# A change to a kernel

A Trainium2 kernel in raw Bass. Each change is traced through the code before it is run; then its result is given, and at the end why.

## The inputs

From the reference program:

~~~python
D_MODEL = 2048
BATCH = 1
SEQ = 256
DEPTH = 1
CHUNK = 64
N_META = 16
Q_BLOCK = 128
N_BRANCH = 2
BRANCH_WIDTH = D_MODEL // 2
HD_A = 128
H_A = BRANCH_WIDTH // HD_A
KV_A = H_A // 2
ROT_A = HD_A // 4
H_IDX = D_MODEL // 128
D_IDX = 64
ROT_IDX = D_IDX // 4
TOPK_MAX = 256
DK_B = 128
H_B = BRANCH_WIDTH // DK_B
DV_B = BRANCH_WIDTH // H_B
ROPE_THETA = 500000.0
EPS = 1e-6
SPLIT_SIZES = (H_A * HD_A, KV_A * HD_A, KV_A * HD_A, BRANCH_WIDTH,
               H_IDX * D_IDX, D_IDX, H_IDX,
               H_B * DK_B, H_B * DK_B, H_B * DV_B, BRANCH_WIDTH,
               N_BRANCH * D_MODEL)
N_IN = sum(SPLIT_SIZES)
GRID_W = 64
HEAD_DIM = 128
N_Q_HEADS = 8
N_KV_HEADS = 2
Q_PER_KV = N_Q_HEADS // N_KV_HEADS
ATTN_W = N_Q_HEADS * HEAD_DIM
KV_W = N_KV_HEADS * HEAD_DIM
ROPE_THETA_2 = 10000.0
HYENA_W = D_MODEL - ATTN_W
HYENA_GROUPS = 8
HYENA_ORDER = 2
SHORT_TAPS = 3
FILTER_EMB = 33
FILTER_HIDDEN = 64
DECAY_TARGET = 1e-2
FAST_DECAY_PCT = 0.3
def setup_inputs(seed=0):
    out = dict(first_inputs(seed))
    for name, value in second_inputs(seed + 1).items():
        if name != "x":
            out[name + "_2"] = value
    return out
def setup_inputs(seed=0):
    import zlib
    import numpy as np
    out = dict(_drawn_inputs(seed))
    spreads = {}
    factors = {'hgrn_lb_logits': 8.0,
     'norm_g': 3.246,
     'q_norm_g': 8.0,
     'k_norm_g': 8.0,
     'idx_k_norm_g': 5.973,
     'hgrn_out_norm_g': 17.35,
     'b_gate_2': 64.0,
     'hy_conv_b_2': 52.792,
     'flt_b1_2': 64.0,
     'flt_b2_2': 64.0,
     'flt_b3_2': 64.0,
     'flt_freq_2': 64.0,
     'q_norm_g_2': 37.091,
     'k_norm_g_2': 28.661,
     'mix_norm_g_2': 2.901,
     'flt_w1_2': 8.0,
     'flt_w2_2': 8.0,
     'flt_w3_2': 8.0,
     'flt_w4_2': 8.0,
     'ffn_norm_g_2': 8.0}
    for name, (base, spread) in spreads.items():
        noise = np.random.default_rng([zlib.crc32(name.encode()), seed]).standard_normal(out[name].shape)
        drawn = base * np.exp(spread * noise) if base else spread * noise
        out[name] = __import__('jax').numpy.asarray(drawn.astype(out[name].dtype))
    for name, factor in factors.items():
        out[name] = (out[name] * factor).astype(out[name].dtype)
    return out
~~~

## The kernel

This version passes the check below. Parts that the changes do not touch are left out, as marked.

~~~python
import math
from contextlib import ExitStack
import numpy as np
import concourse.bass as bass
from concourse import mybir
F32 = mybir.dt.float32
F32R = mybir.dt.float32r
I32 = mybir.dt.int32
ALU = mybir.AluOpType
ACT = mybir.ActivationFunctionType
AX_X = mybir.AxisListType.X
P = 128
D = 2048
T = 256
NT = T // P
# ... lines 16 to 46 left out
def hybrid_layers(nc, a, out):
    ctx = ExitStack()
    with ctx:
# ... lines 50 to 65 left out
        ident = place("ident", [P, P])
# ... lines 67 to 204 left out
        p2 = at("p2", [P, 2, 2, T], F32, d0 + 46 * KB)
# ... lines 206 to 229 left out
        ps = [ctx.enter_context(nc.psum_tensor(f"ps{i}", [P, W], F32)) for i in range(8)]
# ... lines 231 to 253 left out
        half_done = sem("half_done")
# ... lines 255 to 302 left out
        prob_turned = sem("prob_turned")
# ... lines 304 to 331 left out
        p2_ready = sem("p2_ready")
# ... lines 333 to 391 left out
        Q_PROJ2 = Q_OUT1 + 4
# ... lines 393 to 397 left out
        Q_P2 = Q_PROJ2 + len(CHUNKS2)
        GATE_QUAD = [Q_PROJ2 + N_U + c if c < 4 else Q_P2 + 2 + c - 4 for c in range(8)]
# ... lines 400 to 421 left out
        KWT_AT = KW_AT + 4
        KI_AT = KWT_AT + 3
        KIT_AT = KI_AT + 4
        QI_AT = [13, 8 * CHUNK_OF[C_QI + W] + KEEP + 1]
        H_BANK = [2 + k % 6 for k in range(KT)]
        IDX_AT = QI_AT[1] + 7
        IDX_UNITS = [(0, list(range(e + 6 * u, min(e + 6 * u + 6, HI), 2))) for u in range(3) for e in range(2)] \
            + [(1, [h]) for h in range(HI)]
        QA_AT = [8 * CHUNK_OF[C_QA + i * W] + KEEP + 2 for i in range(2)]
        QT_AT = [QA_AT[0] + 3, QA_AT[0] + 5, QA_AT[1] + 3, QA_AT[1] + 7]
        FM_KEEP, FM_TURN, FM_COPY = 3, 5, 7
        RSB_AT = 12
        TAB_AT = 22
        QT_BANK = [5, 5, 5, 5]
        KA_AT = 8 * CHUNK_OF[C_KA] + 7 + FM_COPY + 4
        KT_AT = [KA_AT + 6, KA_AT + 8, KA_AT + 8, KA_AT + 9]
        KT_BANK = [5, 6, 7, 5]
        TOP_AT = [QA_AT[1] + 3, IDX_AT + len(IDX_UNITS) + 2]
        TOP_PER = [1, 1]
        ATT_AT = KT_AT[3] + 3
        ATT_BANK = [2, 6, 7, 5]
        ZA_AT = 8 * CHUNK_OF[C_ZA + W] + KEEP + 2
        OA_AT = ATT_AT + 2 * (NT * HA - 1) + 9
        ZB_AT = max(OA_AT + 2, 8 * CHUNK_OF[C_ZB + W] + KEEP + 1)
        PITCH = [2, 3]
        HG_AT = [8 * CHUNK_OF[C_FB] + KEEP + 1]
        HG_END = [HG_AT[0] + 8 + LEVELS * PITCH[0]]
        HG_AT.append(HG_END[0] + 8)
        HG_END.append(HG_AT[1] + 8 + LEVELS * PITCH[1])
        assert HG_AT[0] >= ZB_AT + 4 and TOP_AT[1] + 8 < ATT_AT + 2 * HA and HG_END[1] + 10 <= 8 * Q_P1
        B0 = 8 * Q_P1
        YT = [(B0 - 3, 2), (B0 - 3, 5), (B0 - 1, 6), (B0 - 1, 7), (B0 + 2, 1), (B0 + 2, 4), (B0 + 4, 1), (B0 + 4, 4)]
        FW_AT = 8 * Q_P1 + 7
        SIN_AT = [FW_AT + 4, FW_AT + 7, FW_AT + 10]
        TAPS_AT = [8 * Q_OUT1 + 4, 8 * Q_OUT1 + 7]
        ABS_AT = TAPS_AT[1] + 4
        SUM_AT = ABS_AT + 2
        SPEC_AT = SUM_AT + 6
        OUT_BANK, SPEC_BANK = [2, 5, 6, 7], [5, 6, 7]
        QN2_AT = [12, 20]
        KN2_AT = 28
        QT2_AT = [17, 25]
        KT2_AT = 33
        ATT2_AT = 36
        ATT2_BANK = [2, 5, 6]
        U_AT = [8 * (3 + v // 2) + 4 * (v % 2) + 3 + FM_KEEP for v in range(12)]
        ROW2_AT = 8
        Z_AT = U_AT[7] + 3
        ZT_AT = Z_AT + 2
        ZT_BANK = [7, 6, 2, 5]
        ZS_AT = [67, 68, 75, 79]
        ZS_BANK = [(2, 5), (6, 7), (2, 5), (2, 5)]
# ... lines 474 to 479 stand in the diff
            [(O1 - 8, 0), (O1 - 7, 1), (O1 - 5, 0), (O1 - 4, 1), (O1 - 3, 3), (O1 - 2, 4), (O1 + 3, 3), (O1 + 3, 4)],
            [(O1 + 21, 2), (O1 + 24, 2), (O1 + 27, 2), (O1 + 29, 5), (O1 + 30, 2), (O1 + 31, 6), (S2 + 3, 6), (S2 + 3, 7)],
            [(O2 - 14, 0), (O2 - 13, 0), (O2 - 12, 0), (O2 - 11, 0), (O2 - 8, 0), (O2 - 6, 0), (O2 - 1, 0), (O2 + 1, 0)],
            [(O2 + 11, 6), (O2 + 12, 7), (O2 + 19, 6), (O2 + 20, 7), (O2 + 27, 6), (O2 + 28, 7), (FF + 1, 2), (FF + 1, 7)],
        ]
        STAT2_AT = [S2 + 6, FF + 6]
        def turned_operand(e):
            def part(w):
                if e in (1, 2):
                    return [x1t[:, w // 2, i, 2 * (w % 2):2 * (w % 2) + 2, :] for i in range(2)]
                return [x[:, 2 * w:2 * w + 2, :] for x in (hf_hi, hf_lo)]
            return part
        def half_blocks(x, lev, which=1):
            n = 2 ** (lev - 1)
            if len(x.shape) == 3:
                return x.rearrange("p i (k s n) -> p i k s n", s=2, n=n)[:, :, :, which, :]
            return x.rearrange("p (k s n) -> p k s n", s=2, n=n)[:, :, which, :]
        def unit_heads_before(u):
            return sum(len(heads) for _b, heads in IDX_UNITS[:u])
        def tile_rows(w, r0, rows, cols):
            return w[r0:r0 + rows, cols].rearrange("(k p) n -> p k n", p=P)
        @block.sync
        def _(sp):
            def load_x(c):
                cols = slice(c * W, (c + 1) * W)
                for b in range(NT):
                    sp.dma_start(xt[:, b, cols], a["x"][0][b * P:(b + 1) * P, cols]).then_inc(x_in[c], 16)
            def load_unit(q, s, src, width=W, first=False):
                if not first:
                    sp.wait_ge(split_lo, 8 * q + 2 * s - 6)
                dst = raw[:, s, :, 0:width]
                if len(src.shape) == 2:
                    dst = dst.rearrange("p k n -> p (k n)")
                sp.dma_start(dst, src).then_inc(raw_in[s], 16)
            def load_cols(q, w, cols, width=W, first=False):
                for s in range(4):
                    load_unit(q, s, tile_rows(w, s * W, W, cols), width, first)
            def load_branches(q, w0, w1, cols):
                for s in range(4):
                    load_unit(q, s, tile_rows((w0, w1)[s // 2], (s % 2) * W, W, cols))
            first_cols = slice(CHUNKS[0][0], CHUNKS[0][0] + W)
            sp.dma_start(ident[:, :], a["c_ident"]).then_inc(first_in, 16)
            load_x(0)
            sp.dma_start(raw[:, 0, 0:2, :], tile_rows(w_in, 0, 2 * P, first_cols)).then_inc(raw_first, 16)
            load_x(1)
            sp.dma_start(raw[:, 0, 2:4, :], tile_rows(w_in, 2 * P, 2 * P, first_cols)).then_inc(raw_in[0], 16)
            load_unit(0, 1, tile_rows(w_in, W, W, first_cols), first=True)
            for s in (2, 3):
                load_x(s)
                load_unit(0, s, tile_rows(w_in, s * W, W, first_cols), first=True)
            sp.dma_start(kw_raw[:, :, :], tile_rows(w_in, 0, D, slice(C_KI, C_KI + DI + HI))).then_inc(kw_in, 16)
            def load_halves(q, w, c0):
# ... lines 532 to 559 left out
            for n in range(N_U):
                if n >= 3:
                    load_halves(Q_PROJ2 + n, a["w_in_2"][0], CHUNKS2[n])
                    continue
                load_cols(Q_PROJ2 + n, a["w_in_2"][0], slice(CHUNKS2[n], CHUNKS2[n] + W))
# ... lines 565 to 699 left out
        def _(act):
# ... lines 701 to 766 left out
            def keep_chunk(n):
# ... lines 768 to 780 left out
                else:
                    func = ACT.Sigmoid
                    i, j = divmod((c0 - C_GATES) // W, D // W)
# ... lines 784 to 836 left out
            def attention_step(g):
# ... lines 838 to 864 left out
                i, r = divmod(g - ATT_AT - 3, 2)
                if r == 0 and 0 <= i < NT * HA:
                    nk = TM - P if i < HA else TM
                    act.wait_ge(logit_max, i + 1)
                    if i >= 2:
                        act.wait_ge(prob_turned, i - 1)
                    act.activation(prob[:, i % 2, 0:nk], logit[:, i % 2, 0:nk], ACT.Exp, bias=sm[:, 0, i % 4:i % 4 + 1],
                                   accum_out=sm[:, 1, i % 4:i % 4 + 1]).then_inc(prob_ready, 1)
                i, r = divmod(g - ATT_AT - 5, 2)
                if r == 0 and 0 <= i < NT * HA:
                    bank = ATT_BANK[i % 4]
                    act.wait_ge(prob_turned, i + 1)
# ... lines 877 to 985 left out
            def filter_step(g):
# ... lines 987 to 994 left out
                i, r = divmod(g - SPEC_AT - 2, 2)
# ... lines 996 to 1019 left out
            def keep_u(n):
                act.wait_ge(half_done, 8 * (Q_PROJ2 + n) + 8)
# ... lines 1022 to 1027 left out
            def attention2_step(g):
# ... lines 1029 to 1047 left out
                i, r = divmod(g - ATT2_AT - 7, 3)
                if r == 0 and 0 <= i < 8:
                    b, h = i // 4, 2 * (i % 4)
                    act.wait_ge(o_prod, base_i + i + 1)
                    act.activation(ya_hi[:, h:h + 2, b * P:(b + 1) * P],
                                   ps[ATT2_BANK[i % 3]][:, 0:2 * P].rearrange("p (h t) -> p h t", t=P),
                                   ACT.Copy).then_inc(ya_hi_kept, 1)
                i, r = divmod(g - ATT2_AT - 5, 3)
                if r == 0 and 0 <= i < 8:
                    act.wait_ge(prob_turned, base_i + i + 1)
                    if i >= 2:
                        act.wait_ge(o_prod, base_i + i - 1)
                    keep_bank(pt2[:, i % 2, :, :, :].rearrange("p h k n -> p (h k n)"),
                              ATT2_BANK[i % 3]).then_inc(pt_kept, 1)
                i, r = divmod(g - ATT2_AT - 2, 3)
                if r == 0 and 0 <= i < 8:
                    act.wait_ge(logit_max, base_i + i + 1)
                    if i >= 2:
                        act.wait_ge(prob_turned, base_i + i - 1)
                    b, h = i // 4, 2 * (i % 4)
                    for x in range(2):
                        c = 2 * (i % 2) + x
                        ins = act.activation(p2[:, i % 2, x, :], ps[ATT2_BANK[i % 3]][:, x * T:(x + 1) * T], ACT.Exp,
# ... lines 1071 to 1073 left out
            def hyena_step(g):
# ... lines 1075 to 1098 left out
                for i in range(4):
                    if g == ZS_AT[i] + 2:
# ... lines 1101 to 1104 left out
                for r in range(4):
                    if g == YH_AT[r] + 5:
# ... lines 1107 to 1109 left out
            for n in range(Q_OUT2 - Q_PROJ2):
                for h in range(8):
                    split_half(Q_PROJ2 + n, h)
# ... lines 1113 to 1118 left out
                    if h == 2 and Q_PROJ2 + n - 1 in GATE_QUAD:
                        c = GATE_QUAD.index(Q_PROJ2 + n - 1)
# ... lines 1121 to 1173 left out
        def _(dve):
# ... lines 1175 to 1364 left out
            def softmax_step(g):
                i, r = divmod(g - ATT_AT - 8, 2)
# ... lines 1367 to 1373 left out
                i, r = divmod(g - ATT_AT - 3, 2)
# ... lines 1375 to 1404 left out
            def hgrn_step(g, half):
# ... lines 1406 to 1429 left out
                lev, r = divmod(e - 8, pitch)
# ... lines 1431 to 1498 left out
            def branch_step(g):
# ... lines 1500 to 1534 left out
                if g == RSB_AT - 1:
                    dve.memset(onesq[:, :], 1.0)
                    dve.tensor_scalar(dg[:, 0:META], ident[:, 0:META], rx[:, 2:3], None, ALU.mult)
                    for b in range(NT):
                        ins = dve.tensor_scalar(dg[:, META + b * P:META + (b + 1) * P], ident[:, :], rx[:, b:b + 1],
# ... lines 1540 to 1634 left out
            def filter_step(g):
# ... lines 1636 to 1679 left out
                i, r = divmod(g - SPEC_AT - 2, 2)
# ... lines 1681 to 1745 left out
            def attention2_step(g):
# ... lines 1747 to 1766 left out
                i, r = divmod(g - ATT2_AT - 7, 3)
                if r == 0 and 0 <= i < 8:
                    b, h = i // 4, 2 * (i % 4)
                    dve.wait_ge(ya_hi_kept, i + 1)
                    dve.tensor_tensor(ya_lo[:, h:h + 2, b * P:(b + 1) * P],
                                      ps[ATT2_BANK[i % 3]][:, 0:2 * P].rearrange("p (h t) -> p h t", t=P),
                                      ya_hi[:, h:h + 2, b * P:(b + 1) * P].bitcast(F32),
                                      ALU.subtract).then_inc(ya_lo_kept, 1)
                i, r = divmod(g - ATT2_AT - 3, 3)
                if r == 0 and 0 <= i < 8:
# ... lines 1777 to 1779 left out
                    dve.tensor_tensor(p2[:, i % 2, :, :], p2[:, i % 2, :, :],
                                      sm[:, 2, c].unsqueeze(2).broadcast_to([P, 2, T]), ALU.mult).then_inc(p2_ready, 1)
                i, r = divmod(g - ATT2_AT - 2, 3)
                if r == 0 and 0 <= i < 8:
                    c = slice(2 * (i % 2), 2 * (i % 2) + 2)
                    dve.wait_ge(logit_prod, base_i + i + 1)
                    link(dve.tensor_reduce(sm[:, 2, c], ps[ATT2_BANK[i % 3]][:, :].rearrange("p (h t) -> p h t", t=T),
# ... lines 1787 to 1790 left out
            def hyena_step(g):
                if g == ROW2_AT:
                    dve.memset(onesm[:, :], 1.0)
                    for b in range(NT):
                        ins = dve.tensor_scalar(dgm[:, b * P:(b + 1) * P], ident[:, :], rx[:, b:b + 1], None, ALU.mult)
# ... lines 1796 to 1800 left out
                for v, e in enumerate(U_AT):
                    if g == e:
                        m, half = v // 2, v % 2
                        dve.wait_ge(half_done, 8 * (Q_PROJ2 + 3 + m) + 4 * half + 4)
# ... lines 1805 to 1860 left out
                for r in range(4):
                    if g == YH_AT[r] + 4:
# ... lines 1863 to 1879 left out
                    if g == YH_AT[r] + 6:
# ... lines 1881 to 1908 left out
            for n in range(Q_OUT2 - Q_PROJ2):
                q = Q_PROJ2 + n
# ... lines 1911 to 1953 left out
            def ffn(n, first, second=False, last=False):
# ... lines 1955 to 1963 left out
                for h in range(8):
                    split_half(Q_FFN + 1 + 2 * n, h)
                    if first and h == 0:
                        dve.memset(onesq2[:, :], 1.0)
                        for b in range(NT):
                            ins = dve.tensor_scalar(dg2[:, b * P:(b + 1) * P], ident[:, :], rx[:, b:b + 1], None, ALU.mult)
                        ins.then_inc(dg_ready, 1)
                    if first and h == 3:
                        dve.wait_ge(rsb_prod, 3)
                        dve.tensor_copy(rsb[:, 0:T], ps[7][:, 0:T]).then_inc(rsb_kept, 1)
                        dve.wait_ge(rsb_kept, 3)
                    if h == (5 if first else 3):
                        scale_gate(n)
                    if h == (7 if first else 5):
                        gate_product(n)
                    if last and h in (5, 6):
                        rest_hid(h - 5, h - 5)
            def rest_hid(k, par):
                dve.wait_ge(hs_hi, k + 1)
                dve.tensor_tensor(st_lo[:, par, :, :], hid[:, bass.ds(k * 4, 4), :],
                                  st_hi[:, par, :, :].bitcast(F32), ALU.subtract).then_inc(hs_lo, 1)
            ffn(0, True)
            ffn(1, False, True)
            with dve.Fori(2, D_FF // W - 1) as n:
                ffn(n, False)
            ffn(D_FF // W - 1, False, False, True)
            for h in range(8):
                split_half(Q_DOWN, h)
                if h == 2:
                    up_product(D_FF // W - 1)
            with dve.Fori(0, (FKT // 4 - 3) // 2) as i:
                for p in range(2):
                    for h in range(8):
                        split_half(Q_DOWN + 1 + p + 2 * i, h)
                        if h == 3:
                            rest_hid(2 * i + 2 + p, p)
            for h in range(8):
                split_half(Q_DOWN + FKT // 4 - 2, h)
                if h == 3:
                    rest_hid(FKT // 4 - 1, 0)
            for h in range(8):
                split_half(Q_DOWN + FKT // 4 - 1, h)
            for j in range(4):
                if j == 0:
                    dve.wait_ge(half_done, 8 * (Q_DOWN + FKT // 4) - 4)
                for b in range(NT):
                    if j >= 2:
                        dve.wait_ge(tail_done, NT * (j - 2) + b + 1)
                    cols = x1[:, b, j * W:(j + 1) * W]
                    dve.tensor_tensor(cols, cols, ps[4 * b + j][:, :], ALU.add).then_inc(final_ready, 1)
        @block.tensor
        def _(pe):
            def product(dst, left, w_h, w_l, first, last):
                hi, lo = left
# ... lines 2018 to 2023 stand in the diff
            def by_tile(q, h, k0, moving, dsts, last):
                pe.wait_ge(split_hi, 8 * q + h + 1)
                for e in range(4):
                    for x in range(2):
                        w_h = w_hi[:, h % 4, e // 2, (e % 2) * T + x * P:(e % 2) * T + (x + 1) * P]
                        for i, part in enumerate(moving(k0 + e)):
                            pe.matmul(dsts[x], w_h, part, start=(k0 + e == 0 and i == 0), stop=False)
                pe.wait_ge(split_lo, 8 * q + h + 1)
                for e in range(4):
                    for x in range(2):
                        w_l = w_lo[:, h % 4, e // 2, (e % 2) * T + x * P:(e % 2) * T + (x + 1) * P]
                        ins = pe.matmul(dsts[x], w_l, moving(k0 + e)[0], start=False, stop=(k0 + e == last))
                ins.then_inc(half_done, 1)
            def turn_step(g):
                for e, src in enumerate((merged, x1, merged2, x1)):
                    for w, (at_slot, bank) in enumerate(TURNS[e]):
                        if g == at_slot and e != 2:
                            if e % 2 == 0:
                                pe.wait_ge(br_kept, 4 * (e // 2) + w // 2 + 1)
                            else:
                                pe.wait_ge(x1_ready, 4 * (e // 2) + w // 2 + 1)
                            if e == 0:
                                pe.wait_ge(gate_sig, 2 if w >= 4 else 1)
                            if e == 1:
                                pe.wait_ge(inv_kept, 1)
                                if w >= 3:
                                    pe.wait_ge(f_done, 4)
                            if e == 3:
                                pe.wait_ge(br_half, 16)
                            held = [v for v in range(w) if TURNS[e][v][1] == bank]
                            if held:
                                pe.wait_ge(turn_lo, 8 * e + held[-1] + 1)
                            for x in range(2):
                                for b in range(NT):
                                    c = (2 * w + x) * P
                                    ins = pe.transpose(ps[bank][:, x * T + b * P:x * T + (b + 1) * P],
                                                       src[:, b, c:c + P], ident[:, :])
                            ins.then_inc(turn_done, 1)
            def turned(e, h):
                pe.wait_ge(turn_lo, 8 * e + h + 1)
            def x1_tile(k, i):
                cols = slice(i * P, (i + 1) * P)
                return x1t[:, k // 4, 0, k % 4, cols], x1t[:, k // 4, 1, k % 4, cols]
            def chunk(q, halves, left, dsts, width=W, step=None, new=None, fresh=False):
                n = 2 * len(halves)
                for x, h in enumerate(halves):
                    if new is not None:
                        turned(new, h)
                    if fresh:
                        pe.wait_ge(y_lo_kept, max(h + 1, 2))
                    first_step = isinstance(q, int) and q == 0 and h == 0
                    if isinstance(q, int) and q == 0 and h:
# ... lines 2076 to 2114 left out
            def turn_units(g):
                for n in FM_BACK:
                    c0 = CHUNKS[n][0]
                    for u in range(4):
                        if g == 8 * n + 3 + 4 * (u // 2) + FM_TURN + 2 * (u % 2):
# ... lines 2120 to 2127 left out
                            if c0 == C_VA:
                                for b, (k, n_k) in enumerate(KEYS):
                                    ins = pe.transpose(ps[2][0:n_k, b * P:(b + 1) * P], src[:, k:k + n_k], ident[:, :])
                                ins.then_inc(fm_turned, 1)
                                continue
                            pe.transpose(ps[2][0:META, 0:P], src[:, 0:META], ident[:, :])
                            for b in range(NT):
                                ins = pe.transpose(ps[2][:, (b + 1) * P:(b + 2) * P],
                                                   src[:, META + b * P:META + (b + 1) * P], ident[:, :])
# ... lines 2137 to 2146 left out
            def turn_h(k):
# ... lines 2148 to 2152 left out
                for b in range(NT):
                    ins = pe.transpose(bank[:, b * P:(b + 1) * P], xt[:, b, k * P:(k + 1) * P], ident[:, :])
# ... lines 2155 to 2158 left out
            pe.transpose(ps[1][:, 0:KT], stage_a[0:KT, :], ident[0:KT, 0:KT]).then_inc(vec_turned, 1)
# ... lines 2160 to 2164 left out
            def attention_step(g):
                if g == KIT_AT:
                    pe.wait_ge(ki_ready, 1)
                    pe.transpose(ps[2][:, 0:META], ki2[0:META, NT, :, :].rearrange("p c d -> p (c d)"),
                                 ident[0:META, 0:META])
                    for b in range(NT):
                        ins = pe.transpose(ps[2][:, META + b * P:META + (b + 1) * P],
                                           ki2[:, b, :, :].rearrange("p c d -> p (c d)"), ident[:, :])
                    ins.then_inc(ki_turned, 1)
                for x in range(2):
                    if g == QI_AT[x] + 2:
                        pe.wait_ge(qi_ready, NT * x + NT)
                        pe.wait_ge(qi_kept, 1) if x else pe.wait_ge(rsb_kept, 1)
                        for i in range(4):
                            for b in range(NT):
                                c = (i % 2) * T + b * P
                                ins = pe.transpose(ps[6 + i // 2][:, c:c + P],
                                                   qi[:, b, (4 * x + i) * P:(4 * x + i + 1) * P], ident[:, :])
# ... lines 2183 to 2200 left out
                for p, at_slot in enumerate(QT_AT):
                    if g == at_slot:
# ... lines 2203 to 2205 left out
                        for i in range(2):
                            for b in range(NT):
                                h = 2 * p + i
                                ins = pe.transpose(ps[QT_BANK[p]][:, i * T + b * P:i * T + (b + 1) * P],
                                                   qa[:, b, h * HD:(h + 1) * HD], ident[:, :])
                        ins.then_inc(q_turned, 1)
                for h, at_slot in enumerate(KT_AT):
                    if g == at_slot:
# ... lines 2214 to 2221 left out
                        pe.transpose(bank[:, 0:META], kam[:, h * HD:(h + 1) * HD], ident[0:META, 0:META])
                        for b in range(NT):
                            ins = pe.transpose(bank[:, META + b * P:META + (b + 1) * P],
                                               ka[:, b, h * HD:(h + 1) * HD], ident[:, :])
                        ins.then_inc(k_turned, 1)
                i, r = divmod(g - ATT_AT - 5, 2)
# ... lines 2228 to 2235 left out
                i, r = divmod(g - ATT_AT - 3, 2)
                if r == 0 and 0 <= i < NT * HA:
                    bank = ps[ATT_BANK[i % 4]]
                    pe.wait_ge(prob_ready, i + 1)
                    for k, (k0, n_k) in enumerate(KEYS[0:2 + i // HA]):
                        ins = pe.transpose(bank[0:n_k, k * P:(k + 1) * P], prob[:, i % 2, k0:k0 + n_k], ident[:, :])
                    ins.then_inc(prob_turned, 1)
                i, r = divmod(g - ATT_AT, 2)
# ... lines 2244 to 2254 left out
            def hgrn_step(g, half):
# ... lines 2256 to 2259 left out
                if e == 4:
# ... lines 2261 to 2265 left out
                    for i in range(2):
                        for x in range(2):
                            for b in range(NT):
                                h = h0 + 2 * i + x
                                ins = pe.transpose(ps[6 + i][:, x * T + b * P:x * T + (b + 1) * P],
                                                   qb[:, b, h * HD:(h + 1) * HD], ident[:, :])
# ... lines 2272 to 2295 left out
                if e == 0:
                    pe.wait_ge(kd_ready, half + 1)
                    pe.wait_ge(level_kept, 2 * (L0 + LEVELS + 1))
                    for i in range(4):
                        ins = pe.transpose(ps[6][0:META, i * P:(i + 1) * P], klm[:, i, :], ident[:, :])
                    ins.then_inc(kd_turned, 1)
                    for i in range(4):
                        ins = pe.transpose(ps[7][:, i * P:(i + 1) * P], kl[:, i, 0:P], ident[:, :])
# ... lines 2304 to 2322 left out
            def y_step(g):
                for i, (at_slot, bank) in enumerate(YT):
                    if g == at_slot:
# ... lines 2326 to 2335 left out
                        for e in range(2):
                            k = 2 * (i % 4) + e
                            for b in range(NT):
                                c = (i // 4) * BW + k * P
                                ins = pe.transpose(ps[bank][:, e * T + b * P:e * T + (b + 1) * P], z[:, b, c:c + P],
                                                   ident[:, :])
                        ins.then_inc(y_turned, 1)
            def branch_step(g):
# ... lines 2344 to 2347 left out
                if g == META_AT:
                    pe.wait_ge(meta_in, 16)
                    pe.wait_ge(h_lo_kept, KT - 3)
                    for k in range(KT):
                        ins = pe.transpose(ps[2][:, k * META:(k + 1) * META], xm[:, k * P:(k + 1) * P],
                                           ident[0:META, 0:META])
# ... lines 2354 to 2361 left out
                if g == KWT_AT:
# ... lines 2363 to 2365 left out
                    for i in range(3):
                        cols = slice(0, META) if i == 2 else slice(META + i * P, META + (i + 1) * P)
                        ins = pe.transpose(ps[5][0:META if i == 2 else P, i * n:(i + 1) * n], kwt[:, cols],
                                           ident[0:n, 0:n])
                    ins.then_inc(kw_stage, 1)
                if g == VEC_AT:
                    pe.wait_ge(stages_in, 16 * N_STAGES)
                    for bank, c0, src, n in ((6, 0, stage_a, 96), (7, 0, stage_b, 74), (7, P, stage_c, 37), (7, 2 * P, stage_g, 32)):
                        pe.transpose(ps[bank][:, c0:c0 + n], src[0:n, :], ident[0:n, 0:n]).then_inc(vec_turned, 1)
# ... lines 2375 to 2392 left out
            def filter_step(g):
# ... lines 2394 to 2419 left out
                i, r = divmod(g - SPEC_AT, 2)
# ... lines 2421 to 2434 left out
                    banks = ((2, 5), (6, 7))[i]
                    def y_tile(k, b):
                        cols = slice(b * P, (b + 1) * P)
                        return y_hi[:, i, k, cols], y_lo[:, i, k, cols]
                    chunk(q, range(4 * i, 4 * i + 4), y_tile, [ps[banks[0]][:, :], ps[banks[1]][:, :]], step=step,
                          fresh=first)
            def gates(q, i):
                chunk(q, range(8), h_tile, [ps[3 * i][:, :], ps[3 * i + 1][:, :]])
            def output(q0, n0, left, new, step=None):
                for j in range(4):
                    if n0 + j >= 2:
                        pe.wait_ge(x1_ready, n0 + j - 1)
                    bank = 3 * (j % 2)
                    chunk(q0 + j, range(8), left, [ps[bank + b][:, :] for b in range(NT)], step=step,
                          new=new if j == 0 else None)
            def merge_step(g):
                y_step(g)
                filter_step(g)
            for j in range(3):
                branches(Q_P1 + j, 2 * j, j == 0, merge_step)
            for i in range(2):
                gates(Q_P1 + 3 + i, i)
            branches(Q_P1 + 5, 6)
            output(Q_OUT1, 0, merged_tile, 0, filter_step)
            base_i = NT * HA
            def attention2_step(g):
                for i in range(2):
                    if g == QT2_AT[i]:
                        pe.wait_ge(rot_ready, 2 * i + 2)
                        if i:
                            pe.wait_ge(qk_kept, i)
                        for x in range(4):
                            for b in range(NT):
                                c = (x % 2) * T + b * P
                                ins = pe.transpose(ps[6 + x // 2][:, c:c + P], uq[:, i, b, x * HD:(x + 1) * HD],
                                                   ident[:, :])
                        ins.then_inc(qk_turned, 1)
                if g == KT2_AT:
                    pe.wait_ge(rot_ready, 6)
                    pe.wait_ge(qk_kept, 2)
                    for h in range(HKV2):
                        for b in range(NT):
                            ins = pe.transpose(ps[6][:, h * T + b * P:h * T + (b + 1) * P],
                                               ukv[:, b, h * HD:(h + 1) * HD], ident[:, :])
                    ins.then_inc(qk_turned, 1)
                i, r = divmod(g - ATT2_AT - 5, 3)
                if r == 0 and 0 <= i < 8:
                    pe.wait_ge(pt_kept, base_i + i + 1)
                    kv = 2 * (i % 4) // (HQ2 // HKV2)
                    for x in range(2):
                        for k in range(NT):
                            ins = pe.matmul(ps[ATT2_BANK[i % 3]][:, x * P:(x + 1) * P],
# ... lines 2487 to 2500 stand in the diff
                    if i == 0:
                        pe.wait_ge(qk_kept, 3)
                    if i >= 3:
                        pe.wait_ge(ya_lo_kept, i - 2)
                    for x in range(2):
# ... lines 2506 to 2511 stand in the diff
                    pe.matmul(ps[2][:, 0:T], onesm[:, :], dgm[:, :], start=True, stop=True).then_inc(rsb_prod, 1)
                w = g - ZT_AT
                if 0 <= w < 4:
                    pe.wait_ge(z_ready, 1)
                    if w:
                        pe.wait_ge(ya_lo_kept, 5 + w)
                    b = w // 2
                    for x in range(4):
                        i = 4 * (w % 2) + x
                        src = ut[:, 2 * BKT + i, :].rearrange("p (n s) -> p s n", s=2)[:, b, :]
                        ins = pe.transpose(ps[ZT_BANK[w]][:, x * P:(x + 1) * P], src, ident[:, :])
                    ins.then_inc(z_turned, 1)
                for i in range(4):
                    if g == ZS_AT[i]:
                        c, part = i // 2, i % 2
                        pe.wait_ge(zt_kept, 4)
                        if i >= 2:
                            pe.wait_ge(z_formed, i if i == 3 else 1)
                        for b in range(NT):
                            ins = pe.matmul(ps[ZS_BANK[i][b]][:, :], (t_cos, t_sin)[part][:, b, :],
                                            zt[:, b, c * W:(c + 1) * W], start=True, stop=True)
                        ins.then_inc(z_spec, 1)
                for r in range(4):
                    if g == YH_AT[r]:
                        pe.wait_ge(y_spec, r // 2 + 1)
                        if r == 1:
                            pe.wait_ge(u_conv, 24)
                        if r >= 2:
                            pe.wait_ge(y_done, r - 1)
                        for x in range(2):
                            i = (2 * r + x) % 4
                            for b in range(NT):
                                for part in range(2):
                                    ins = pe.matmul(ps[6 + r % 2][:, x * T + b * P:x * T + (b + 1) * P],
                                                    spec[:, 2 * part + b, i * P:(i + 1) * P],
                                                    (i_cos, i_sin)[part][:, b, :], start=(part == 0), stop=(part == 1))
                        ins.then_inc(yh_prod, 1)
            def chunk_wide(q, h, k0, moving, banks, last, step=None):
                by_tile(q, h, k0, moving, [ps[bank][:, 0:T] for bank in banks], last)
                if step is not None:
                    step(8 * q + h)
                turn_step(8 * q + h)
            def x1_moving(k):
                return x1t[:, k // 4, 0, k % 4, :], x1t[:, k // 4, 1, k % 4, :]
            def yh_moving(k):
                return yh[:, k // 4, 0, k % 4, :], yh[:, k // 4, 1, k % 4, :]
            def ya_moving(k):
                return ya_hi[:, k, :], ya_lo[:, k, :]
            def gate2(q):
                c = GATE_QUAD.index(q)
                for h in range(8):
                    half = h // 4
                    if h % 4 == 0:
                        if c:
# ... lines 2566 to 2571 stand in the diff
                pe.wait_ge(yh_lo_kept, 4)
                for h in range(8):
                    i, half = h // 4, h // 2 % 2
                    if h % 2 == 0 and 4 * j + h // 2 >= 2:
                        pe.wait_ge(br_half, 4 * j + h // 2 - 1)
                    chunk_wide(q, h, 4 * (h % 2), (yh_moving, ya_moving)[i], ((2, 5), (6, 7))[half], BKT - 1)
            def chunk_u(n, step):
                q, m = Q_PROJ2 + n, n - 3
                for h in range(8):
                    half = h // 4
                    if h % 4 == 0:
                        if m:
                            pe.wait_ge(u_turned, 2 * m - 1 + half)
                        else:
                            pe.wait_ge(chunk_kept, N_PROJ + 2 + half)
                    by_tile(q, h, 4 * (h % 4), x1_moving, [ps[3 * (1 - half) + x][:, 0:T] for x in range(2)], KT - 1)
                    step(8 * q + h)
                    turn_step(8 * q + h)
            def branch2_step(g):
                attention2_step(g - 8 * Q_PROJ2)
                hyena_step(g - 8 * Q_PROJ2)
            for n in range(Q_OUT2 - Q_PROJ2):
                q = Q_PROJ2 + n
                if 3 <= n < N_U:
                    chunk_u(n, branch2_step)
                elif q in GATE_QUAD:
                    gate2(q)
                elif q in P_QUAD:
                    branches2(q)
                else:
                    if n == 2:
                        pe.wait_ge(chunk_kept, N_PROJ + n - 1)
                    else:
                        pe.wait_ge(x1_ready, 3 + n)
                    chunk(q, range(8), x1_tile, [ps[3 * (n % 2) + b][:, :] for b in range(NT)], step=branch2_step,
                          new=1 if n == 0 else None)
            output(Q_OUT2, 4, x1_tile, 2)
            def ht_moving(k):
                return hf_hi[:, k, :], hf_lo[:, k, :]
            def chunk_ff(q, banks, new=None, step=None):
                for h in range(8):
                    if new is not None:
                        turned(new, 2 * (2 * (h // 4) + h % 2) + 1)
                    by_tile(q, h, 8 * (h // 4) + 4 * (h % 2), ht_moving,
                            [ps[banks[2 * (h // 2 % 2) + x]][:, 0:T] for x in range(2)], KT - 1)
                    if step is not None:
                        step(h)
            def turn_ff(h):
                turn_step(FF + h)
            def ffn(n, first):
                q = Q_FFN + 2 * n
                if first:
                    pe.wait_ge(x1_ready, 7)
                    chunk_ff(q, FF_BANKS[0], new=3, step=turn_ff)
                else:
                    pe.wait_ge(g_kept, n)
                    chunk_ff(q, FF_BANKS[0])
                if not first:
                    pe.wait_ge(hid_ready, n)
                def row_scale(h):
# ... lines 2632 to 2637 stand in the diff
            ffn(0, True)
            with pe.Fori(1, D_FF // W) as n:
                ffn(n, False)
            def down_step(k, par, h, s, outs, first, last):
                pe.wait_ge(split_hi, 8 * (Q_DOWN + k) + h + 1)
                for bank, e, cols in outs:
                    by_high(ps[bank][:, :], (st_hi[:, par, s, cols], st_lo[:, par, s, cols]), w_hi[:, h % 4, e, :], first)
                pe.wait_ge(split_lo, 8 * (Q_DOWN + k) + h + 1)
                for bank, e, cols in outs:
                    ins = pe.matmul(ps[bank][:, :], st_hi[:, par, s, cols], w_lo[:, h % 4, e, :], start=False, stop=last)
                ins.then_inc(half_done, 1)
            def down_last(k, par):
                pe.wait_ge(hs_lo, k + 1)
                for h in range(8):
                    s = 2 * (h // 2 % 2) + h % 2
                    outs = [(4 * b + 2 * (h // 4) + e, e, slice(b * P, (b + 1) * P)) for e in range(2) for b in range(NT)]
                    if h == 7:
                        pe.wait_ge(split_lo, 8 * (Q_DOWN + k) + h + 1)
                        for bank, e, cols in outs:
                            product(ps[bank][:, :], (st_hi[:, par, s, cols], st_lo[:, par, s, cols]),
                                    w_hi[:, h % 4, e, :], w_lo[:, h % 4, e, :], False, True).then_inc(tail_done, 1)
                    else:
# ... lines 2660 to 2665 stand in the diff
                                             for e in range(2) for b in range(NT)], first and s == 0, False)
                    if first and h == 0:
                        pe.wait_ge(hid_ready, D_FF // W)
            down(0, 0, True)
            with pe.Fori(0, (FKT // 4 - 3) // 2) as i:
                for p in range(2):
                    down(2 * i + 1 + p, 1 - p, False)
            down(FKT // 4 - 2, 1, False)
            down_last(FKT // 4 - 1, 0)
def constants():
    f = np.float32
    pos = np.arange(TM, dtype=f)
    def rope(rot):
        inv = np.power(f(THETA_1), -np.arange(0, rot, 2, dtype=f) / f(rot)).astype(f)
        ang = pos[:, None] * inv[None, :]
        return np.stack([np.cos(ang), np.sin(ang)], axis=1).astype(f)
    c = {"c_ident": np.eye(P, dtype=f), "c_rope_a": rope(ROT_A), "c_rope_i": rope(ROT_I)}
    tok = np.arange(T)
    inv = (f(THETA_2) ** (-np.arange(0, 64, 2, dtype=f) / f(64))).astype(f)
    ang = np.stack([(tok // GRID_W).astype(f)[:, None] * inv, (tok % GRID_W).astype(f)[:, None] * inv], axis=1)
    c["c_rope_2"] = np.stack([np.cos(ang), np.sin(ang)], axis=1).astype(f)
    s, t = np.arange(P)[:, None], np.arange(P)[None, :]
    m = [s == t] + [(s >> n == t >> n) & ((s >> (n - 1)) & 1 == 0) & ((t >> (n - 1)) & 1 == 1)
                    for n in range(1, LEVELS + 1)]
    c["c_masks"] = np.ascontiguousarray(np.stack(m, axis=1).astype(np.int32))
    order = np.concatenate([tok[0::2], tok[1::2]])
    w = 2 * np.pi * np.outer(order, tok[0:P] + 0.5) / (2 * T)
    c["c_cos"], c["c_sin"] = (np.ascontiguousarray(x.reshape(2, P, P).transpose(1, 0, 2)).astype(f)
                              for x in (np.cos(w), np.sin(w)))
    c["c_icos"], c["c_isin"] = (np.ascontiguousarray((x.T / T).reshape(P, 2, P)).astype(f)
                                for x in (np.cos(w), np.sin(w)))
    at = np.arange(T, dtype=f)
    bands = np.linspace(1e-4, 15, 16, dtype=f)
    arg = (f(2.0 * math.pi) * at / f(T))[:, None] * bands[None, :]
    cos, sin = (x(arg.astype(np.float64)).astype(f) for x in (np.cos, lambda y: -np.sin(y)))
    for table, flips in ((cos, COS_ULPS), (sin, SIN_ULPS)):
        bits = table.reshape(-1).view(np.int32)
        for step, where in flips.items():
            bits[where] += step
    feats = np.concatenate([(at / f(T - 1))[:, None], cos, sin], axis=1)
    u = feats.view(np.uint32)
    hi = ((u + np.uint32(0x7FF) + ((u >> np.uint32(12)) & np.uint32(1))) & np.uint32(0xFFFFF000)).view(f)
    parts = np.stack([feats, hi, feats - hi], axis=0)[:, order]
    parts = parts.reshape(3, 2, P, FEATS // 3, 3).transpose(3, 1, 4, 0, 2)
    c["c_features"] = np.ascontiguousarray(parts.reshape(2 * FEATS // 3, 9 * P))
    deltas = np.abs(np.linspace(math.log(1e-2) / 1.5, math.log(1e-2) / 0.3, BW, dtype=f))
    c["c_decay"] = np.ascontiguousarray(np.exp(-(at / f(T - 1))[:, None] * deltas[None, :]).astype(f)[order])
    return c
COS_ULPS = {1: [105, 259, 498, 623, 738, 865, 947, 974, 1095, 1105, 1238, 1389, 1390, 1397, 1534, 1622, 1770, 1871,
                2138, 2171, 2425, 2462, 2686, 2781, 3011, 3123, 3505, 3510, 3548, 3725, 3736, 3925, 4006],
            -1: [677, 806, 1260, 1329, 1514, 1543, 2181, 2429, 2740, 2747, 3018, 3308, 3557, 3591, 3626, 3635, 3778]}
SIN_ULPS = {1: [34, 97, 161, 662, 739, 813, 946, 1060, 1074, 1133, 1138, 1143, 1194, 1585, 1669, 2047, 2081, 2191,
# ... lines 2718 to 2737 left out
~~~

## The check

Each version is built for the chip and then run in the instruction-level simulator with its race detector on. The run must end, and the outputs must be finite and agree with the reference within bounds. A version can fail by a data race, a semaphore race, a deadlock, NaN or inf, wrong values, a read of memory that it has not written, or a refusal by the build. The simulator fills memory that was never written with NaN and refuses most reads of bytes that still belong to an earlier tile. The race detector takes semaphore waits and drains, with what follows from them, as order. Queue order serves between TensorE's matmuls and transposes, except in the row-tile case below; on another engine it does not order a compute instruction's write after an earlier compute instruction's read, whatever the distance. It also counts as data races, when nothing orders them, two engines on one PSUM bank and 32-partition quadrant, reads included; two matmuls from different row tiles of one tiling mode into one bank and quadrant; and two Pool instructions in which different Q7 cores both read or both write the same 16 partitions, the cores being counted from each operand's start partition. A wait on an engine's compute instruction covers its earlier compute instructions. Most reads of SBUF or PSUM bytes last written under another tensor's name are refused, padding included.

## Change 1, to the kernel above

~~~diff
--- before.py
+++ after.py
@@ -474,6 +474,7 @@
         ZX_AT = [70, 71, 79, 82]
         ZP_AT = [[72, 73, 75, 76, 77, 78], [85, 86, 87, 89, 90, 91]]
         YH_AT = [79, 80, 93, 95]
+        SETTLE_AT = [72, 76, 84, 96]
         N_STREAM2 = 8 * (Q_OUT2 - Q_PROJ2)
         O1, S2, O2, FF = 8 * Q_OUT1, 8 * Q_PROJ2, 8 * Q_OUT2, 8 * Q_FFN
         TURNS = [
@@ -2018,6 +2019,8 @@
                 pe.matmul(dst, hi, w_h, start=first, stop=False)
                 pe.matmul(dst, hi, w_l, start=False, stop=False)
                 return pe.matmul(dst, lo, w_h, start=False, stop=last)
+            def settle(dst):
+                pe.transpose(dst, ident[:, :], ident[:, :])
             def by_high(dst, left, w_h, first):
                 pe.matmul(dst, left[0], w_h, start=first, stop=False)
                 pe.matmul(dst, left[1], w_h, start=False, stop=False)
@@ -2487,14 +2490,6 @@
                                             ukv[:, k, (HKV2 + kv) * HD:(HKV2 + kv + 1) * HD],
                                             pt2[:, i % 2, x, k, :], start=(k == 0), stop=(k == NT - 1))
                     ins.then_inc(o_prod, 1)
-                i, r = divmod(g - ATT2_AT - 3, 3)
-                if r == 0 and 0 <= i < 8:
-                    pe.wait_ge(p2_ready, i + 1)
-                    for x in range(2):
-                        for k in range(NT):
-                            ins = pe.transpose(ps[ATT2_BANK[i % 3]][:, (2 * x + k) * P:(2 * x + k + 1) * P],
-                                               p2[:, i % 2, x, k * P:(k + 1) * P], ident[:, :])
-                    ins.then_inc(prob_turned, 1)
                 i, r = divmod(g - ATT2_AT, 3)
                 if r == 0 and 0 <= i < 8:
                     b, h = i // 4, 2 * (i % 4)
@@ -2506,6 +2501,14 @@
                         ins = pe.matmul(ps[ATT2_BANK[i % 3]][:, x * T:(x + 1) * T], qt2[:, h + x, b * P:(b + 1) * P],
                                         kt2[:, h // (HQ2 // HKV2), :], start=True, stop=True)
                     ins.then_inc(logit_prod, 1)
+                i, r = divmod(g - ATT2_AT - 3, 3)
+                if r == 0 and 0 <= i < 8:
+                    pe.wait_ge(p2_ready, i + 1)
+                    for x in range(2):
+                        for k in range(NT):
+                            ins = pe.transpose(ps[ATT2_BANK[i % 3]][:, (2 * x + k) * P:(2 * x + k + 1) * P],
+                                               p2[:, i % 2, x, k * P:(k + 1) * P], ident[:, :])
+                    ins.then_inc(prob_turned, 1)
             def hyena_step(g):
                 if g == ROW2_AT + 2:
                     pe.wait_ge(dg_ready, 2)
@@ -2566,6 +2569,8 @@
                             pe.wait_ge(gate_biased, 2 * c - 1 + half)
                         else:
                             pe.wait_ge(u_turned, 11 + half)
+                    if 8 * (q - Q_PROJ2) + h in SETTLE_AT:
+                        settle(ps[3 * (1 - half)][:, T:T + P])
                     chunk_wide(q, h, 4 * (h % 4), x1_moving, (3 * (1 - half), 3 * (1 - half) + 1), KT - 1, branch2_step)
             def branches2(q):
                 j = P_QUAD.index(q)
@@ -2632,6 +2637,7 @@
                     if h == 0:
                         pe.wait_ge(dg_ready, 3)
                         pe.matmul(ps[7][:, 0:T], onesq2[:, :], dg2[:, :], start=True, stop=True).then_inc(rsb_prod, 1)
+                        settle(ps[6][:, 0:P])
                     if h == 1:
                         pe.wait_ge(rsb_kept, 3)
                 chunk_ff(q + 1, FF_BANKS[1], step=row_scale if first else None)
@@ -2660,6 +2666,8 @@
                         down_step(k, par, h, s, outs, False, s == 3)
             def down(k, par, first):
                 pe.wait_ge(hs_lo, k + 1)
+                if first:
+                    settle(ps[0][:, 0:P])
                 for h in range(8):
                     s = h // 2
                     down_step(k, par, h, s, [(4 * b + 2 * (h % 2) + e, e, slice(b * P, (b + 1) * P))
~~~

### Trace

1. Hunks in order.
 - `SETTLE_AT = [72, 76, 84, 96]`: new list of slots counted from Q_PROJ2.
 - `settle(dst)`: a PE transpose of `ident` by `ident` into a [P, P] PSUM slice, no semaphore.
 - `attention2_step`: the `p2_ready` transpose block moves from before the logit block (`g - ATT2_AT`) to after it.
 - `gate2`: `settle(ps[3*(1-half)][:, T:T+P])` before `chunk_wide`, in listed slots; banks 3 or 0, columns 256 to 383.
 - `row_scale`, h == 0: `settle(ps[6][:, 0:P])` after the `rsb_prod` matmul into `ps[7]`.
 - `down`, first: `settle(ps[0][:, 0:P])` after the `hs_lo` wait.

2. The moved block. Transposes for i run at g = ATT2_AT+3+3i; logits for j run at g = ATT2_AT+3j. Both have r == 0 at the same g, with j = i+1. At g = ATT2_AT+3: formerly transposes 0 then logits 1; now logits 1 then transposes 0. Banks: `ATT2_BANK[i % 3]` is 2 for i=0 and 5 for j=1, so they differ.

3. Does the new order make a cycle? Logits j wait on `qk_kept` 3 when j is 0, and on `ya_lo_kept, j - 2` when j >= 3. At j=3 (g = ATT2_AT+9) the wait is `ya_lo_kept` 1, i.e. DVE's subtraction for i=0 at g = ATT2_AT+7. That needs `ya_hi_kept` 1, ACT's copy at ATT2_AT+7, which needs `o_prod` for i=0, issued by PE at ATT2_AT+5. Transposes 2, now after logits 3, are not needed for any of these. On DVE, p2 scaling for i=2 sits at ATT2_AT+9, later than the +7 item. ACT's exp for i=2 is at ATT2_AT+8. No cycle there.

4. Is anything needed by the transposes now starved by logits? DVE's max for j is at ATT2_AT+2+3j and comes after in its order. Transposes i wait `p2_ready` i+1, whose chain needs logits i, issued three slots earlier. For j=7 at +21 the wait is `ya_lo_kept` 5, i=4 at DVE slot +19, needing `o_prod` 4 at PE slot +17. Last transposes i=7 at +24: j=8 is out of range, so only the transposes run. Closed.

5. Is `i` disturbed? Each block recomputes `i, r`; `b, h` are recomputed in the logit block. The transpose block uses only its own i, x and k. What follows is `def hyena_step`, so no leftover use.

6. PSUM reuse: logits j write bank `j % 3`, previously read by ACT and DVE copies for i = j-3, covered by the `ya_lo_kept` wait; the transposes for i = j-1 use a different bank. The write of transposes into the logit bank i relies on `p2_ready`, which follows ACT's exp and DVE's max. Those waits moved along with the block. `prob_turned` counts increase in the same order on PE.

7. `gate2` settles. ATT2_AT=36; GATE_QUAD for c<4 is `Q_PROJ2 + N_U + c`. `chunk_u` runs n from 3 to N_U-1; U_AT has v of 12, two per m, giving m 0..5, so N_U = 9. Gate chunks c=0..3 cover slots 72–79, 80–87, 88–95, 96–103. Slots 72, 76, 84, 96 give (c,half) = (0,0), (0,1), (1,1), (3,0): banks 3, 0, 0, 3.

8. Who reads those banks at that time? The settle stands after the waits: c=0 `u_turned` 11 and 12, else `gate_biased` 2c-1+half: 2 at slot 84, 5 at slot 96. For each, the very next matmul of `by_tile` (`start=(k0 + e == 0 and i == 0)`, k0 = 0 at h % 4 == 0) writes the same bank. The earlier user of bank 0 before slot 84 is c=0, half 1, the second gate half: value 2 fits. Before slot 96, bank 3's is c=2, half 0, the fifth: value 5 fits. At c=0, `chunk_u` with m=5 used those banks as units 11 and 12, which `11 + half` covers.

9. Could the settle erase a sum? All four slots have h % 4 == 0, so no group is open in that bank, and `start` clears its bits next. Columns 256 to 383 fall outside `[:, 0:T]`. `TURNS[2]` names bank 0, but `turn_step` skips it through `e != 2`; the attention and hyena banks are 2, 5, 6, 7.

10. `row_scale` settle, bank 6. It runs after `by_tile` h=0 of `chunk_ff(q + 1, FF_BANKS[1])`. `FF_BANKS` is left out. Is bank 6 open then? h=0 and h=1 use `banks[0]` and `banks[1]`, h=2 starts the other pair. `down` at h=0 writes 0, 1, 4, 5 before the `hid_ready` wait and 2, 3, 6, 7 after it, which suggests up banks 2, 3, 6, 7. The pairing itself is not printed, so no fault is shown. Previous bank 6 readers are turns of e=3; `turned(3, 7)` in the gate chunk waits `turn_lo` 32, covering all of them.

11. `down` settle, bank 0: after `hs_lo` 1. DVE's `rest_hid(0, 0)` runs in the last `ffn` at h=5, after `scale_gate` at h=3 and `gate_product` at h=5 on the same queue. Does `split_hi` between settle and the old first write carry needed order? The gate reads precede `hs_lo` on DVE, so it adds nothing there; any ACT reads in the gate helper bodies are left out. The first matmul then has `start` through `first and s == 0`, at h=0, and clears bank 0 again.

12. Operand legality: `settle` reads SBUF `ident` [128, 128] twice and writes PSUM, as `turn_step` does with `ident`. Its load precedes by far; `place("ident", ...)` is its own name, though the placement body is left out. Neighbours are TensorE instructions with full row tiles, so queue order serves; the Trainium skill's PSUM page states that PE writes land in issue order.

13. The riskiest new access is the bank 0 write in `down`, closed by `pe.wait_ge(hs_lo, k + 1)`, followed by bank 6 in `row_scale`. The swapped blocks use different banks and keep their waits. No failure follows from the printed lines; the forecast is a pass.

Verdict before the run: it passes the check (chance of passing: 82 in 100).

### Result

The version passed the check. It also gave the right result on a Trainium2 chip.

## Why change 1 passed

A near version failed with a data race:

~~~text
PsumBankConflict: PSUM bank conflict (core 0): DVE READ(ps3) and the earlier PE WRITE(ps3) both use PSUM bank 3, partitions 0-31, and nothing orders them: the earlier instruction is PE instruction #5802 and engine DVE is only synchronized with PE instructions through #5774.
Prior Instruction I-14288 :  PE Matmult out=[dt.float32@ps3_set+256:[[512, 128], [1, 128]]] in=[dt.float32@ident_55_set:[[128, 128], [1, 128]], dt.float32@ident_55_set:[[128, 128], [1, 128]]] start_tensor_calc=True stop_tensor_calc=True is_transpose=True tile_size=(128, 128) tile_position=(0, 0) 
[cut]
~~~

From that version to this one:

~~~diff
--- before.py
+++ after.py
@@ -475,4 +475,5 @@
         ZP_AT = [[72, 73, 75, 76, 77, 78], [85, 86, 87, 89, 90, 91]]
         YH_AT = [79, 80, 93, 95]
+        SETTLE_AT = [72, 76, 84, 96]
         N_STREAM2 = 8 * (Q_OUT2 - Q_PROJ2)
         O1, S2, O2, FF = 8 * Q_OUT1, 8 * Q_PROJ2, 8 * Q_OUT2, 8 * Q_FFN
@@ -2549,6 +2550,4 @@
                                                     (i_cos, i_sin)[part][:, b, :], start=(part == 0), stop=(part == 1))
                         ins.then_inc(yh_prod, 1)
-                if g in ZS_AT or g in YH_AT:
-                    settle(ps[0 if g % 8 < 4 else 3][:, T:T + P])
             def chunk_wide(q, h, k0, moving, banks, last, step=None):
                 by_tile(q, h, k0, moving, [ps[bank][:, 0:T] for bank in banks], last)
@@ -2571,4 +2570,6 @@
                         else:
                             pe.wait_ge(u_turned, 11 + half)
+                    if 8 * (q - Q_PROJ2) + h in SETTLE_AT:
+                        settle(ps[3 * (1 - half)][:, T:T + P])
                     chunk_wide(q, h, 4 * (h % 4), x1_moving, (3 * (1 - half), 3 * (1 - half) + 1), KT - 1, branch2_step)
             def branches2(q):
~~~

The easiest place to break is the new write into banks 0 and 3. In `gate2` each half fills one bank pair while the other pair, just finished, is being read out. `settle(ps[3 * (1 - half)][:, T:T + P])` stands after `pe.wait_ge(gate_biased, 2 * c - 1 + half)` or `pe.wait_ge(u_turned, 11 + half)`, and targets the pair about to be started. Slots 72, 76, 84, 96 give banks 3, 0, 0, 3 under waits for 11, 12, 2, 5. All four have h % 4 == 0, so no sum is open there.

The near version called `settle(ps[0 if g % 8 < 4 else 3][:, T:T + P])` from `hyena_step`, after `by_tile`. In the second half of a chunk that is bank 3, the pair just handed over, with no wait behind it. Its message fits: a transpose of `ident` into ps3 at offset 256, unordered with a DVE read of ps3. Which slot it was is not printed. Disjoint columns do not help: the rule, in the skill's PSUM page and the message, goes by bank and 32-partition quadrant.

The moved transposes share a slot with logits of another bank (i=0 in bank 2, i=1 in 5) and kept their `p2_ready` wait.

The trace in hindsight. The forecast was right. Step 8 decided it: it matched each settle to the wait in front of it and to the earlier user of that bank, and its values 11, 12, 2 and 5 recount correctly. Step 10 rested on the left-out `FF_BANKS`, step 11 on unprinted gate helpers, and step 12 on the left-out placement of `ident`; the pass settles these for the check and the chip run. Step 13 ranked bank 0 in `down` as riskiest, while the near version broke in bank 3, the place step 8 had closed.

To carry over. When a TensorE write is added to a PSUM bank that alternates between filling and read-out, check that it stands after the wait that frees that bank and before that bank's next starting matmul; unused columns of the bank give no protection.
